# A change to a kernel

A Trainium2 kernel in raw Bass. Each change is traced through the code before it is run; then its result is given, and at the end why.

## The inputs

From the reference program:

~~~python
D_MODEL = 1024
BATCH = 1
SEQ = 256
DEPTH = 2
CHUNK = 64
N_META = 16
N_PAD = CHUNK - N_META
N_MIXERS = 2
RMS_EPS = 1e-6
L2_EPS = 1e-6
GDN_QK_HEADS = 8
GDN_V_HEADS = 16
GDN_HEAD_DIM = 128
GDN_CONV = 4
GDN_KEY_DIM = GDN_QK_HEADS * GDN_HEAD_DIM
GDN_VAL_DIM = GDN_V_HEADS * GDN_HEAD_DIM
GDN_QKV_DIM = 2 * GDN_KEY_DIM + GDN_VAL_DIM
GDN_IN = GDN_QKV_DIM + GDN_VAL_DIM + 2 * GDN_V_HEADS
ML_HEADS = 4
ML_QK_DIM = 128
ML_V_DIM = 256
ML_GATE_CAP = 15.0
ML_QK_TOT = ML_HEADS * ML_QK_DIM
ML_V_TOT = ML_HEADS * ML_V_DIM
ML_IN = 2 * ML_QK_TOT + 2 * ML_V_TOT + 2 * ML_HEADS
FFN_DIM = 2816
FFN_CONV = 3
N_GDN_LAYERS = (DEPTH + 1) // 2
N_ML_LAYERS = DEPTH // 2
CONV_WIDTH = 512
CONV_K = 3
SWA_HEADS = 8
SWA_KV_HEADS = 2
SWA_HEAD_DIM = 64
WINDOW = 128
SWA_BLOCK = 128
GLA_HEADS = 4
GLA_DK = 64
GLA_DV = 128
GLA_GATE_RANK = 16
GLA_GATE_TAU = 16.0
GLA_CHUNK = 64
MLA_HEADS = 4
MLA_Q_RANK = 256
MLA_KV_RANK = 128
MLA_NOPE = 64
MLA_ROPE = 32
MLA_V = 128
MLA_BLOCK = 128
def setup_inputs(seed=0):
    out = dict(first_inputs(seed))
    for name, value in second_inputs(seed + 1).items():
        if name != "x":
            out[name + "_2"] = value
    return out
def setup_inputs(seed=0):
    import zlib
    import numpy as np
    out = dict(_drawn_inputs(seed))
    spreads = {}
    factors = {'ev_sinks_2': 8.0,
     'od_gla_w_gate_2': 3.784,
     'od_gla_b_gate_2': 8.0,
     'od_gla_norm_g_2': 8.0,
     'od_mla_q_norm_g_2': 8.0,
     'od_mla_kv_norm_g_2': 8.0}
    for name, (base, spread) in spreads.items():
        noise = np.random.default_rng([zlib.crc32(name.encode()), seed]).standard_normal(out[name].shape)
        drawn = base * np.exp(spread * noise) if base else spread * noise
        out[name] = __import__('jax').numpy.asarray(drawn.astype(out[name].dtype))
    for name, factor in factors.items():
        out[name] = (out[name] * factor).astype(out[name].dtype)
    return out
~~~

## The kernel

This version passes the check below. Parts that the changes do not touch are left out, as marked.

~~~python
from contextlib import ExitStack
import numpy as np
import concourse.bass as bass
from concourse import mybir
from concourse.alu_op_type import AluOpType as ALU
F32 = mybir.dt.float32
F32R = mybir.dt.float32r
ACT = mybir.ActivationFunctionType
AX = mybir.AxisListType.X
P = 128
D = 1024
KC = D // P
N_META, SEQ = 16, 256
T1 = N_META + SEQ
T2 = SEQ
# ... lines 16 to 18 left out
GK, GV, GD = 8, 16, 128
# ... lines 20 to 36 left out
AHEAD = 3
# ... lines 38 to 93 left out
PHASES = [("gdn_in", "tiles", 48), ("gdn_out", "wide", 16), ("up0", "tiles", 44), ("down0", "wide", 22),
          ("ml_in", "tiles", 25), ("ml_out", "wide", 8), ("up1", "tiles", 44), ("down1", "wide", 22),
          ("ev_in", "tiles", 18), ("ev_out", "wide", 8), ("up2", "tiles", 44), ("down2", "wide", 22),
          ("od_in", "tiles", 17), ("od_out", "wide", 8), ("up3", "tiles", 44), ("down3", "wide", 22)]
FIRST_BLOCK, _n = {}, 0
for _name, _kind, _count in PHASES:
    FIRST_BLOCK[_name] = _n
    _n += _count
NBLOCKS = _n
COUNT = {n: c for n, _, c in PHASES}
def constants():
# ... lines 105 to 129 left out
    ang = (np.arange(T2, dtype=np.float32)[:, None] * freq[None]).T
# ... lines 131 to 142 left out
def lay_out(a):
# ... lines 144 to 148 left out
    def ffn(gate, up, down):
        both = np.stack([gate.reshape(D, FC, P), up.reshape(D, FC, P)], 2).reshape(D, 2 * f)
# ... lines 151 to 155 left out
    both = np.stack([values.reshape(D, 4, P), inputs.reshape(D, 4, P)], 2).reshape(D, 1024)
# ... lines 157 to 160 left out
    none = np.zeros((D, 48), np.float32)
# ... lines 162 to 164 left out
    mlg = np.zeros((D, P), np.float32)
# ... lines 166 to 181 left out
    def rows(v):
        return v.reshape(-1, P).T
    put("norm_w", rows(a["norm_w"].reshape(8, D)))
# ... lines 185 to 196 left out
    for name in ("ln_mix", "ln_ffn"):
        put(name, rows(np.stack([a[name + "_g_2"], a[name + "_b_2"]], 1).reshape(4, D)))
# ... lines 199 to 214 left out
    hs = np.concatenate([a["meta_tokens"], a["x"][0]], 0).T.reshape(KC, P, T1).transpose(1, 0, 2)
# ... lines 216 to 219 left out
def build(nc, stream, params, consts, mla, hs_in, out, table):
# ... lines 221 to 238 left out
    rs, rsr = shared("rs", [P, 2, T1], "rsr", [P, 2, T1])
# ... lines 240 to 253 left out
    def cn(name, rows=P, lo=0, cols=None):
# ... lines 255 to 263 left out
    block_used = sem("block_used")
# ... lines 265 to 283 left out
                sp.dma_start(raw[:, s, :], stream[(r + 1) * SLOTS + s]).then_inc(block_loaded[s], 16)
        for n in range(rounds * SLOTS, NBLOCKS):
            sp.wait_ge(block_split, n - SLOTS + 1)
            sp.dma_start(raw[:, n % SLOTS, :], stream[n]).then_inc(block_loaded[n % SLOTS], 16)
    def split_hi(act, n, i=0):
        s = n % SLOTS
        act.wait_ge(block_loaded[s], i * (16 * 8 // SLOTS) + 16 * (n // SLOTS + 1))
        if n >= SLOTS:
            act.wait_ge(block_used, i * 8 + (n - SLOTS + 1))
        nc.scalar.activation(whi[:, s, :], raw[:, s, :], ACT.Copy).then_inc(hi_split, 1)
    def split_lo(dve, n, i=0):
        s = n % SLOTS
        dve.wait_ge(hi_split, i * 8 + (n + 1))
# ... lines 297 to 302 stand in the diff
        if n >= 16:
            with engine.Fori(0, n // 8) as i:
                for j in range(8):
                    split(engine, b0 + j, i)
        for j in range(n // 8 * 8 if n >= 16 else 0, n):
            split(engine, b0 + j)
    def three(out_, slot, c, hi, lo, start, stop):
        w = slice(c * P, (c + 1) * P)
        nc.tensor.matmul(out_, whi[:, slot, w], hi, start=start, stop=False)
        nc.tensor.matmul(out_, whi[:, slot, w], lo, start=False, stop=False)
        return nc.tensor.matmul(out_, wlo[:, slot, w], hi, start=False, stop=stop)
    def pe_tiles(pe, phase, g0, name, count=None, meanwhile=lambda k: None):
        b0, n = FIRST_BLOCK[phase], count or COUNT[phase]
        T = width(phase)
        mm = nc.tensor.matmul
        for k in range(KC + 1):
            if k < KC:
                w = slice(k * P, (k + 1) * P)
                pe.wait_ge(*S("norm", "act").at(f"{name}_hi{k}"))
                for j in range(AHEAD):
# ... lines 323 to 326 left out
                    mm(o, whi[:, s, w], xs[:, k, 0:T], start=(k == 0), stop=False)
                    mm(o, wlo[:, s, w], xs[:, k, 0:T], start=False, stop=False)
            if k:
                meanwhile(k - 1)
                w = slice((k - 1) * P, k * P)
                pe.wait_ge(*S("norm", "dve").at(f"{name}_lo{k - 1}"))
                for j in range(AHEAD):
                    last = mm(rhs_out(g0 + j, phase), whi[:, (b0 + j) % SLOTS, w], xs[:, KC + k - 1, 0:T], start=False, stop=(k == KC))
                    if k == KC:
                        last.then_inc(block_used, 1)
        def tile(j, i=0):
# ... lines 338 to 340 left out
            for k in range(KC):
                last = three(rhs_out(g, phase), (b0 + j) % SLOTS, k, xs[:, k, 0:T], xs[:, KC + k, 0:T], k == 0, k == KC - 1)
            last.then_inc(block_used, 1)
        turns = (n - AHEAD) // 8
        if turns:
            with pe.Fori(0, turns) as i:
                for j in range(AHEAD, AHEAD + 8):
                    tile(j, i)
        for j in range(AHEAD + turns * 8, n):
            tile(j)
    def width(phase):
        if FIRST_BLOCK[phase] < FIRST_BLOCK["ev_in"]:
            return T1
        return TB if phase in ("up2", "od_in", "up3") else T2
    def rhs_out(g, phase):
        return bank[g % 8][:, 0:width(phase)]
    def wide_done(engine, phase, m):
        if m < 7:
            engine.wait_ge(*S("wide", "pe").at(f"{phase}_m{m}"))
        else:
            engine.wait_ge(block_used, used_after(phase))
    ML_HALF = 24
    def pe_wide(pe, phase, g0, ready, bank_ready=lambda pe, b: None):
# ... lines 364 to 388 stand in the diff
                rows(k)
    def pe_sum(pe, name, g, src, T):
        pe.wait_ge(bank_free, g + 1)
        for m in range(KC):
# ... lines 393 to 401 stand in the diff
        pe_sum(pe, name, g, lambda m: sq[:, m, :], T1)
    def pre_act(act, name, g, ready, meanwhile=lambda: None):
        for m in range(KC):
            ready(act, m)
            nc.scalar.activation(sq[:, m, :], hs[:, m, :], ACT.Square).then_inc(*S("norm", "act").mark(f"{name}_{m}"))
        meanwhile()
        act_scale(act, name, g, rs[:, 0, :], T1, D, eps_1)
        pre_act_hi(act, name)
    def pre_dve(dve, name, row):
        dve.wait_ge(*S("norm", "act").at(f"{name}_scale"))
        for m in range(KC):
            nc.vector.scalar_tensor_tensor(y[:, m, :], hs[:, m, :], pv("norm_w", row * KC + m), rs[:, 0, :],
                                           ALU.mult, ALU.mult).then_inc(*S("norm", "dve").mark(f"{name}_x{m}"))
# ... lines 415 to 426 left out
    def mix_dve(dve, name, src, n, ready):
        ready(dve)
        for k in range(n):
            T = src(k).shape[1]
            dve.wait_ge(*S("norm", "act").at(f"{name}_hi{k}"))
            nc.vector.tensor_tensor(hf[:, n + k, 0:T], src(k), hf[:, k, 0:T].bitcast(F32), ALU.subtract
# ... lines 433 to 438 left out
    def sums_pe(pe, name, src, g, parts, T):
        for m, first, last_one in parts:
# ... lines 441 to 444 left out
            last = nc.tensor.matmul(bank[g % 8][:, 0:T], ones, ap, start=first, stop=last_one)
# ... lines 446 to 455 left out
    def post_act(act, name, g, phase):
# ... lines 457 to 459 left out
        split_hi(act, used_after(phase) + AHEAD - 1)
        act.wait_ge(*S("norm", "pe").at(name))
        nc.scalar.activation(rs[:, 1, :], bank[g % 8][:, 0:T1], ACT.Ln, bias=eps_1, scale=1.0 / D).then_inc(*S("norm", "act").mark(f"{name}_ln"))
        act.wait_ge(*S("norm", "act").at(f"{name}_ln"))
        nc.scalar.activation(rs[:, 1, :], rs[:, 1, :], ACT.Exp, scale=-0.5).then_inc(*S("norm", "act").mark(f"{name}_scale"))
    def post_dve(dve, name, g, row, split):
# ... lines 466 to 475 left out
        for m in range(1, AHEAD + 2):
            scaled(m)
        split()
        for m in range(AHEAD + 2, KC):
# ... lines 480 to 483 left out
    def add_y(dve, name, m):
        v = S("norm", "dve")
        nc.vector.tensor_tensor(y[:, m, :], y[:, m, :], rs[:, 1, :], ALU.mult).then_inc(*v.mark(f"{name}_y{m}"))
        dve.wait_ge(*v.at(f"{name}_y{m}"))
        nc.vector.tensor_tensor(hs[:, m, :], hs[:, m, :], y[:, m, :], ALU.add).then_inc(*v.mark(f"{name}_h{m}"))
    def pair_sum(dve, name, m, T):
        v = S("norm", "dve")
        dve.wait_ge(*S("norm", "act").at(f"{name}_{m}"))
        nc.vector.tensor_tensor(sq[:, m, 0:T], sq[:, m - 1, 0:T], sq[:, m, 0:T], ALU.add).then_inc(*v.mark(f"{name}_pair{m}"))
    def pairs_in_wave(pe, name, g, T):
        def src(m):
            return "dve", f"{name}_pair{m}", sq[:, m, 0:T]
        def meanwhile(k):
            if k % 2 == 0 and k:
                sums_pe(pe, name, src, g, ((k - 1, k == 2, False),), T)
            if k == KC - 1:
                sums_pe(pe, name, src, g, ((KC - 1, False, True),), T)
        return meanwhile
    def next_dve(dve, post, name, row, phase):
        def lo(m):
            dve.wait_ge(*S("norm", "act").at(f"{name}_hi{m}"))
            nc.vector.scalar_tensor_tensor(xs[:, KC + m, :], hs[:, m, :], pv("norm_w", row * KC + m), xs[:, m, :].bitcast(F32),
                                           ALU.mult, ALU.subtract).then_inc(*S("norm", "dve").mark(f"{name}_lo{m}"))
        for m in range(KC):
            add_y(dve, post, m)
            if m:
                lo(m - 1)
            if m % 2 == 0 and m:
                pair_sum(dve, name, m - 1, T1)
# ... lines 513 to 518 stand in the diff
            nc.scalar.activation(xs[:, m, :], hs[:, m, :], ACT.Copy, scale=pv("norm_w", row * KC + m)).then_inc(*S("norm", "act").mark(f"{name}_hi{m}"))
# ... lines 520 to 526 stand in the diff
            nc.vector.tensor_tensor(xs[:, KC + m, 0:T2], X(m), xs[:, m, 0:T2].bitcast(F32), ALU.subtract
                                    ).then_inc(*S("norm", "dve").mark(f"{name}_lo{m}"))
        for m in range(KC):
            add_y(dve, post, m)
            if m:
                lo(m - 1)
        lo(KC - 1)
        split_lo(dve, fourth("ev_in"))
    def last_act(act, post, name):
        for m in range(KC):
            act.wait_ge(*S("norm", "dve").at(f"{post}_h{m}"))
            nc.scalar.activation(xs[:, m, 0:T2], X(m), ACT.Copy).then_inc(*S("norm", "act").mark(f"{name}_hi{m}"))
            if m == 4:
                split_hi(act, fourth("ev_in"))
# ... lines 541 to 563 left out
            i = loop.enter_context(engine.Fori(0, 5))
            if steps_:
                loop.enter_context(steps_.repeat(5))
            for j in range(4):
                pair(j, i, 0)
        for j in range(2):
            pair(j, None, 40)
    def ffn_tiles(f, g0, j, i, base):
        t = 2 * j + base
        if f < 2:
            lo = AT[f"ffn{f}"][0]
            W = par[:, lo:lo + 176].rearrange("p (t k) -> p t k", k=4)
            w = [W[:, i * 8 + (t + a) if i is not None else t + a, :] for a in range(2)]
# ... lines 577 to 596 stand in the diff
            else:
                for a in range(2):
                    wb = w_bias[:, 2 * j + a:2 * j + a + 1]
                    act.wait_ge(*v.at(f"u{f}_{base}_{j}{a}", i))
                    nc.scalar.activation(wb, tiles[a][0][:, T2:T2 + 1], ACT.Copy).then_inc(*st.mark(f"wb{f}_{base}_{j}{a}"))
# ... lines 602 to 608 stand in the diff
        T = T1 if f < 2 else T2
        dve.wait_ge(*S("norm", "act").at(f"pre{2 * f + 1}_scale" if f < 2 else f"ln{2 * f - 4}v_scale"))
        def pair(j, i, base):
            t, ii = base + 2 * j, 0 if i is None else i
            tiles = ffn_tiles(f, g0, j, i, base)
            def scaled(a):
                dve.wait_ge(block_used, ii * 8 + (b0 + t + a + 1))
# ... lines 616 to 631 stand in the diff
        def pair(j, i, base):
            ii = 0 if i is None else i
            k = base // 2 + j
            h = cv[:, 2 * j + 1, 0:T]
            hi = hf[:, k if i is None else i * 4 + k, 0:T]
            lo = hf[:, FC + k if i is None else i * 4 + (FC + k), 0:T]
            if f < 2:
                pool.wait_ge(*S("ffn", "act").at(f"silu{f}_{base}_{j}", i))
                nc.gpsimd.tensor_tensor(h, cv[:, 2 * j, 0:T], h, ALU.mult).then_inc(*st.mark(f"h{f}_{base}_{j}"))
                pool.wait_ge(*st.at(f"h{f}_{base}_{j}", i))
            else:
                pool.wait_ge(bank_free, ii * 8 + (8 + g0 + base + 2 * j + 2))
            nc.gpsimd.tensor_copy(hi, h).then_inc(*st.mark(f"hi{f}_{base}_{j}"))
# ... lines 645 to 653 left out
    for name, n in (("pre0", 1), ("gdn_g", 1), ("gdn_in", 32), ("gdn_out", 8), ("post0", 1), ("pre1", 1), ("up0", 44), ("down0", 8),
                    ("post1", 1), ("pre2", 1), ("ml_in", 13), ("ml_out", 8), ("post2", 1), ("pre3", 1), ("up1", 44),
                    ("down1", 8), ("post3", 1),
                    ("ev_in", 6), ("ev_out", 8), ("lm0", 1), ("lv0", 1), ("up2", 44), ("down2", 8), ("lm1", 1), ("lv1", 1),
                    ("od_in", 17), ("od_out", 8), ("lm2", 1), ("lv2", 1), ("up3", 44), ("down3", 8), ("lm3", 1), ("lv3", 1)):
        G[name] = _g
        _g += n
    def used_after(phase):
        return FIRST_BLOCK[phase] + COUNT[phase]
# ... lines 663 to 711 left out
    def gates_pe(pe, name, g, cols, base, width, T, rhs, ready):
        w = pv(base, 0, KC * width).rearrange("p (k n) -> p k n", k=KC)
        for n, (lo, m) in enumerate(cols):
            pe.wait_ge(bank_free, g + n + 1)
            for k in range(KC):
                if n == 0:
                    pe.wait_ge(*ready(k))
                last = nc.tensor.matmul(bank[(g + n) % 8][0:m, 0:T], w[:, k, lo:lo + m], rhs(k), start=(k == 0), stop=(k == KC - 1))
# ... lines 720 to 723 left out
        rows = lambda name: pv(name, rows=GROWS)
# ... lines 725 to 742 left out
    def gdn_squares_pool(pool):
        pl, c0 = S("gdn", "pool"), CONV0["gdn_in"]
        pool.wait_ge(*S("gates", "pe").at("gdn0"))
        for t in range(2 * GK):
            pool.wait_ge(conv_taken, 8 + c0 + t + 1)
            dst = (y, sq)[t // GK][:, t % GK, :]
            nc.gpsimd.tensor_tensor(dst, big[:, t, :], big[:, t, :], ALU.mult).then_inc(*pl.mark(f"sq{t}"))
# ... lines 750 to 753 left out
    def gdn_in_dve(dve):
        st_, g0, b0 = S("gin", "dve"), G["gdn_in"], FIRST_BLOCK["gdn_in"]
        dve.wait_ge(bank_free, 8 + g0)
        with dve.Fori(0, 4) as i, st_.repeat(4):
            for j in range(4):
                split_lo(dve, b0 + 2 * j + AHEAD, i)
                conv_rest(dve, st_, S("gin", "act"), f"c{j}", gdn_in_tiles(j, i), i, 4)
                split_lo(dve, b0 + 2 * j + AHEAD + 1, i)
    def gdn_in_act(act):
        st_, g0, b0, c0 = S("gin", "act"), G["gdn_in"], FIRST_BLOCK["gdn_in"], CONV0["gdn_in"]
        with act.Fori(0, 4) as i, st_.repeat(4):
            for j in range(4):
                split_hi(act, b0 + 2 * j + AHEAD, i)
                act.wait_ge(block_used, i * 8 + (b0 + 2 * j + 2))
# ... lines 768 to 770 left out
                split_hi(act, b0 + 2 * j + AHEAD + 1, i)
# ... lines 772 to 774 left out
    Z0 = FIRST_BLOCK["gdn_in"] + 2 * GK + GV
    def z_pe(pe, j):
# ... lines 777 to 784 left out
        last.then_inc(block_used, 1)
    def z_out_act(act, j):
        act.wait_ge(block_used, Z0 + j + 1)
        nc.scalar.activation(big[:, 32 + j, :], bank[3 + j % 2][:, 0:T1], ACT.Copy).then_inc(*S("gdn", "act").mark(f"z{j}"))
    def gdn_pe(pe):
# ... lines 790 to 849 left out
        for k in range(GK):
# ... lines 851 to 859 left out
            if k > 1:
                pe.wait_ge(*a_.at(f"D{k - 2}"))
# ... lines 862 to 1081 left out
    def gdn_act(act):
        m, v, a_, pl = S("gdn", "pe"), S("gdn", "dve"), S("gdn", "act"), S("gdn", "pool")
        A = nc.scalar.activation
        split = lambda j: split_hi(act, Z0 + j + AHEAD)
# ... lines 1086 to 1114 left out
        for k in range(GK):
# ... lines 1116 to 1121 left out
            for a in range(2):
                for c in (1, 2):
                    w = slice(256 * a + (c - 1) * P, 256 * a + c * P)
                    A(decay[k % 2][:, w], bank[EB[k % 2]][:, w], ACT.Exp, bias=col(bias, c, 2 * k + a)
                      ).then_inc(*a_.mark(f"D{k}" if (a, c) == (1, 2) else f"D{k}_{a}{c}"))
# ... lines 1127 to 1257 left out
    def gdn_dve(dve):
        m, v, a_, pl = S("gdn", "pe"), S("gdn", "dve"), S("gdn", "act"), S("gdn", "pool")
        tt, ts, stt = nc.vector.tensor_tensor, nc.vector.tensor_scalar, nc.vector.scalar_tensor_tensor
        split = lambda j: split_lo(dve, Z0 + j + AHEAD)
# ... lines 1262 to 1292 left out
        for k in range(GK):
            dve.wait_ge(*a_.at(f"D{k}"))
# ... lines 1295 to 1351 left out
        for q in range(4):
            w = slice(32 * q, 32 * q + 32)
            if q < 3:
                t_col = slice(32 * (q % 2), 32 * (q % 2) + 32)
                nc.vector.transpose(TD[w, :, t_col].rearrange("p n j -> p j n"), u_lane[w, :, :]).then_inc(*v.mark(f"T{q}"))
# ... lines 1357 to 1428 left out
    def gdn_pool(pool):
# ... lines 1430 to 1442 left out
        for k in range(GK):
            pool.wait_ge(*a_.at(f"D{k}"))
# ... lines 1445 to 1478 left out
    vt = work[:, 3640:4408].rearrange("p (b d) -> p b d", b=3)
    n_sq = [work[:, 5176 + s * T1:5176 + (s + 1) * T1] for s in range(2)]
    d_sq = work[:, 6424:6424 + T1]
    ML_FIRST = 13
    _b = lambda n: bank[(G["ml_in"] + n) % 8]
    ML_A, ML_B, ML_C, ML_D, ML_E, ML_F = (_b(n) for n in (5, 6, 7, 10, 11, 12))
    ml_bank = lambda t: _b(t) if t < ML_FIRST else _b(8 + (t - ML_FIRST) % 2)
    VB = [(ML_D, ML_E)] + [(ML_A, ML_B)] * (MH - 1)
    def ml_gates_act(act, split):
        g, s, v = G["ml_in"], S("ml", "act"), S("ml", "dve")
        A = nc.scalar.activation
        nc.scalar.preload_act_table_set(SIGMOID)
# ... lines 1491 to 1497 stand in the diff
        A(i_row, i_row, ACT.Identity, bias=pv("ml_ib", rows=MH)).then_inc(*s.mark("ib"))
        act.wait_ge(*s.at("fb"))
        A(f_row, f_row, ACT.Tanh, scale=1.0 / GATE_CAP).then_inc(*s.mark("tf"))
        act.wait_ge(*s.at("ib"))
        A(i_row, i_row, ACT.Tanh, scale=1.0 / GATE_CAP).then_inc(*s.mark("i"))
        nc.scalar.preload_act_table_set(LN_EXP)
        act.wait_ge(*s.at("tf"))
        A(s_row, f_row, ACT.Abs).then_inc(*s.mark("af"))
        act.wait_ge(*s.at("af"))
        A(s_row, s_row, ACT.Exp, scale=-GATE_CAP).then_inc(*s.mark("ef"))
        act.wait_ge(*s.at("ef"))
        A(s_row, s_row, ACT.Ln, bias=1.0).then_inc(*s.mark("lf"))
        split(2)
    def scan(dve, s, tag, src, other, op, T, meanwhile=lambda n: None):
        step, n = 1, 0
        while step < T:
            if n:
                dve.wait_ge(*s.at(f"{tag}{n - 1}"))
            nc.vector.tensor_tensor(other[..., step:T], src[..., step:T], src[..., 0:T - step], op).then_inc(*s.mark(f"{tag}{n}a"))
            nc.vector.tensor_copy(other[..., 0:step], src[..., 0:step]).then_inc(*s.mark(f"{tag}{n}"))
            src, other = other, src
            meanwhile(n)
            step, n = step * 2, n + 1
        dve.wait_ge(*s.at(f"{tag}{n - 1}"))
        return src
    def ml_product(dve, t):
        s = S("ml", "dve")
        dve.wait_ge(block_used, FIRST_BLOCK["ml_in"] + t + 1)
# ... lines 1526 to 1533 stand in the diff
        ts, stt, tt = nc.vector.tensor_scalar, nc.vector.scalar_tensor_tensor, nc.vector.tensor_tensor
        dve.wait_ge(*S("norm", "act").at("pre2_scale"))
# ... lines 1536 to 1542 stand in the diff
        dve.wait_ge(*s.at("minf"))
        tt(f_row, f_row, s_row, ALU.subtract).then_inc(*s.mark("logf"))
        ml_tile_dve(dve, 3)
        dve.wait_ge(*s.at("logf"))
        between = {2: 4, 6: 5}
        b = scan(dve, s, "b", f_row, t4_row, ALU.add, T1, lambda n: ml_tile_dve(dve, between[n]) if n in between else None)
        ml_tile_dve(dve, 6)
        stt(c_row, i_row, GATE_CAP, b, ALU.mult, ALU.subtract).then_inc(*s.mark("c"))
        nc.vector.tensor_copy(bsum_row, b).then_inc(*s.mark("bsum"))
        dve.wait_ge(*s.at("bsum"))
        nc.vector.tensor_copy(f_row, c_row).then_inc(*s.mark("c2"))
        dve.wait_ge(*s.at("c2"))
        between = {2: 7, 6: 8}
# ... lines 1556 to 1565 left out
    def ml_in_act(act):
        b0 = FIRST_BLOCK["ml_in"]
        ml_gates_act(act, lambda t: split_hi(act, b0 + t + TAIL))
        for t in range(3, 6):
            split_hi(act, b0 + t + TAIL)
# ... lines 1571 to 1574 left out
        for t in range(6, 13):
            split_hi(act, b0 + t + TAIL)
    def ml_tile_pe(pe, t):
        n = FIRST_BLOCK["ml_in"] + t
# ... lines 1579 to 1585 left out
        last.then_inc(block_used, 1)
# ... lines 1587 to 1663 left out
    def ml_act(act):
        m, v, a_ = S("ml", "pe"), S("ml", "dve"), S("ml", "act")
        A = nc.scalar.activation
        step = lambda t: split_hi(act, FIRST_BLOCK["ml_in"] + t + TAIL)
# ... lines 1668 to 1691 left out
        def scale(h):
# ... lines 1693 to 1695 left out
            A(rden, rden, ACT.Exp, scale=-0.5).then_inc(*a_.mark(f"rs{h}"))
# ... lines 1697 to 1723 left out
    def ml_dve(dve):
# ... lines 1725 to 1750 left out
        def scaled(h):
            dve.wait_ge(*a_.at(f"rs{h}"))
# ... lines 1753 to 1806 left out
    def ln_src(name):
        def src(m):
            return ("dve", f"{name}_ysum{YSUM - 1}", rs[:, 1, 0:T2]) if m == 0 else ("dve", f"{name}_y{m}", yt(m))
# ... lines 1810 to 1813 left out
                                                  (6, False, False), (7, False, True)), T2)
        keep_clock(pe, g + 1, 8)
    def ln_act(act, n, which, layer, phase):
        name, g, a_ = f"ln{n}", G[f"lm{n}"], S("norm", "act")
        gain, beta = (pv(which, (2 * layer + s) * KC, KC) for s in range(2))
        if phase:
            act.wait_ge(block_used, used_after(PHASE_BEFORE[phase]) - 1)
            nc.scalar.activation(xs[:, 0:KC, T2:TB], alone(beta, 2), ACT.Copy).then_inc(*a_.mark(f"{name}_bhi"))
        for m in range(KC):
            act.wait_ge(*S("norm", "dve").at(f"{name}_c{m}"))
            if phase:
                nc.scalar.activation(xs[:, m, 0:T2], yt(m), ACT.Copy, scale=gain[:, m:m + 1]).then_inc(*a_.mark(f"{name}_hi{m}"))
            nc.scalar.activation(sqt(m), yt(m), ACT.Square).then_inc(*a_.mark(f"{name}v_{m}"))
# ... lines 1827 to 1833 stand in the diff
        stt = nc.vector.scalar_tensor_tensor
        gain, beta = (pv(which, (2 * layer + s) * KC, KC) for s in range(2))
        total = rs[:, 1, 0:T2]
        for m in range(KC):
            wide_done(dve, wide, m)
            stt(yt(m), X(m), ALPHA, bank[(g - 8 + m) % 8][:, 0:T2], ALU.mult, ALU.add).then_inc(*st.mark(f"{name}_y{m}"))
            if 1 <= m < YSUM:
                dve.wait_ge(*st.at(f"{name}_y{m}"))
                if m > 1:
                    dve.wait_ge(*st.at(f"{name}_ysum{m - 1}"))
                nc.vector.tensor_tensor(total, yt(0) if m == 1 else total, yt(m), ALU.add).then_inc(*st.mark(f"{name}_ysum{m}"))
            if m == 1:
                nc.vector.memset(w_bias[:, 0:1], 0.0).then_inc(bank_free, 1)
# ... lines 1847 to 1856 left out
                ).then_inc(*st.mark(f"{name}_lo{m}"))
        dve.wait_ge(*S("norm", "pe").at(name + "m"))
        for m in range(KC):
            stt(yt(m), bank[g % 8][:, 0:T2], -1.0 / D, yt(m), ALU.mult, ALU.add).then_inc(*st.mark(f"{name}_c{m}"))
            if m == KC - 1:
                dve.wait_ge(*st.at(f"{name}_c{m}"))
                nc.vector.memset(w_bias[:, 0:1], 0.0).then_inc(bank_free, 1)
            if phase and m:
                lo(m - 1)
            if m % 2 == 0 and m:
                pair_sum(dve, name + "v", m - 1, T2)
        if phase:
            lo(KC - 1)
# ... lines 1870 to 1875 stand in the diff
        for m in range(KC):
            nc.vector.scalar_tensor_tensor(yt(m), yt(m), pv(which, 2 * layer * KC + m), rs[:, 0, 0:T2], ALU.mult, ALU.mult
                                           ).then_inc(*st.mark(f"ln{n}_g{m}"))
    def residual_act(act, n, which, layer):
        for m in range(KC):
            act.wait_ge(*S("norm", "dve").at(f"ln{n}_g{m}"))
            nc.scalar.activation(X(m), yt(m), ACT.Identity, bias=pv(which, (2 * layer + 1) * KC + m)).then_inc(*S("norm", "act").mark(f"ln{n}_x{m}"))
    PHASE_BEFORE = {"up2": "ev_out", "od_in": "down2", "up3": "od_out"}
    EV_FIRST = 6
    def ev_in_act(act):
        g0, b0 = G["ev_in"], FIRST_BLOCK["ev_in"]
        for t in range(EV_FIRST):
            split_hi(act, b0 + t + TAIL)
            act.wait_ge(block_used, b0 + t + 1)
            nc.scalar.activation(big[:, 12 + t, 0:T2], bank[(g0 + t) % 8][:, 0:T2], ACT.Copy).then_inc(bank_free, 1)
    OD_KINDS = [(ACT.Identity, 0.125)] * 2 + [(ACT.Identity, 1.0)] * 6 + [(ACT.Silu, 1.0)] * 4 + [(ACT.Identity, 1.0)] * 5
    def od_in_act(act):
# ... lines 1893 to 1899 stand in the diff
            nc.scalar.activation(big[:, t, 0:T2], bk[:, 0:T2], fn, scale=scale, bias=wb).then_inc(bank_free, 1)
    def od_in_dve(dve):
        g0, b0, v = G["od_in"], FIRST_BLOCK["od_in"], S("od", "dve")
        dve.wait_ge(*S("norm", "act").at("ln1v_scale"))
        for t in range(COUNT["od_in"]):
# ... lines 1905 to 1911 stand in the diff
    probs = work[:, 0:2048]
    ptr = work[:, 2048:4096]
    st8 = lambda k: work[:, 4096 + 8 * k:4104 + 8 * k]
    qrot = [work[0:96, 4160 + h * T2:4160 + (h + 1) * T2] for h in range(4)]
    krot = [work[0:96, 5184 + h * T2:5184 + (h + 1) * T2] for h in range(4)]
    spare = big[:, 18:24, :].rearrange("p a b -> p (a b)")
    vmla = spare[:, 0:1024].rearrange("p (b d) -> p b d", b=2)
    vswa = spare[:, 1024:1280].rearrange("p (b d) -> p b d", b=2)
    krr, tmp96 = work[0:96, 6208:6464], work[0:96, 6464:6720]
    def halves(U):
        return range(U // 2), range(U // 2, U)
    def attn_pe(pe, ph, units, vtok, meanwhile=lambda n: None):
        m, v, a_ = S(ph, "pe"), S(ph, "dve"), S(ph, "act")
        mm = nc.tensor.matmul
        U = len(units)
        for n in range(QB):
# ... lines 1928 to 1935 left out
            meanwhile(2 * n)
# ... lines 1937 to 1945 left out
            meanwhile(2 * n + 1)
# ... lines 1947 to 1954 left out
    def attn_act(act, ph, U, sink, slot, meanwhile=lambda n: None):
        m, v, a_ = S(ph, "pe"), S(ph, "dve"), S(ph, "act")
        A = nc.scalar.activation
        for n in range(QB):
# ... lines 1959 to 1967 left out
            meanwhile(2 * n)
# ... lines 1969 to 1972 left out
            meanwhile(2 * n + 1)
# ... lines 1974 to 1976 left out
    def attn_dve(dve, ph, U, scale, mask, sink, meanwhile=lambda n: None):
        m, v, a_ = S(ph, "pe"), S(ph, "dve"), S(ph, "act")
        ts, stt, tt = nc.vector.tensor_scalar, nc.vector.scalar_tensor_tensor, nc.vector.tensor_tensor
        for n in range(QB):
# ... lines 1981 to 1989 left out
            for us in halves(U):
# ... lines 1991 to 1994 left out
                if sink:
                    tt(mx, mx, pv("sinks", 0, 8)[:, w], ALU.max).then_inc(*v.mark(f"ms{n}_{us[0]}"))
                    dve.wait_ge(*v.at(f"ms{n}_{us[0]}"))
                    tt(es, pv("sinks", 0, 8)[:, w], mx, ALU.subtract).then_inc(*v.mark(f"es{n}_{us[0]}"))
                ts(ng, mx, -1.0, None, ALU.mult).then_inc(*v.mark(f"e{n}_{us[0]}"))
            meanwhile(2 * n)
# ... lines 2001 to 2012 left out
            meanwhile(2 * n + 1)
# ... lines 2014 to 2054 left out
    def ev_tile_pe(pe, j):
        n = FIRST_BLOCK["ev_in"] + j
# ... lines 2057 to 2063 left out
        last.then_inc(block_used, 1)
# ... lines 2065 to 2091 left out
    def even_act(act):
        v, m, a_ = S("swa", "dve"), S("swa", "pe"), S("swa", "act")
        A = nc.scalar.activation
        b0 = FIRST_BLOCK["ev_in"]
        def tile(j):
            split_hi(act, b0 + j + TAIL)
            if j < 14 and j % 2 == 0:
                act.wait_ge(block_used, b0 + j + 1)
# ... lines 2100 to 2145 left out
    def even_dve(dve):
        v, m, a_, e = S("swa", "dve"), S("swa", "pe"), S("swa", "act"), S("ev", "dve")
        ts, stt, tt = nc.vector.tensor_scalar, nc.vector.scalar_tensor_tensor, nc.vector.tensor_tensor
        b0 = FIRST_BLOCK["ev_in"]
        mask, sinks = cn("swa_mask"), pv("sinks", 0, 8)
        def tile(j):
            split_lo(dve, b0 + j + TAIL)
            if j < 14 and j % 2:
                z = cv[:, (j - 7) // 2, 0:T2]
                dve.wait_ge(block_used, b0 + j + 1)
                dve.wait_ge(*S("ev", "act").at(f"tile{j - 1}"))
                tt(z, z, bank[5][:, 0:T2], ALU.mult).then_inc(*e.mark(f"tile{j}"))
            if j >= 14:
                dve.wait_ge(block_used, b0 + j + 1)
# ... lines 2160 to 2169 left out
        def masked(j):
# ... lines 2171 to 2184 left out
            tt(mx, mx, sk, ALU.max).then_inc(*v.mark(f"ms{j}"))
            dve.wait_ge(*v.at(f"ms{j}"))
# ... lines 2187 to 2243 left out
    def gla_scores_pe(pe, parts):
        mm = nc.tensor.matmul
        for part in parts:
# ... lines 2247 to 2249 left out
            for h in range(4):
# ... lines 2251 to 2258 left out
                elif part == PH:
# ... lines 2260 to 2277 left out
    def gla_keys_dve(dve, parts):
        v, tt = S("gla", "dve"), nc.vector.tensor_tensor
        b = LB_SUM
        for part in parts:
# ... lines 2282 to 2288 left out
            else:
                n = part - PH
                size = 64 << n
                for t in range(2):
                    halves = b[:, t, :].rearrange("p (n two k) -> p n two k", two=2, k=size)
                    r = halves[:, :, 0, size - 1].unsqueeze(2).to_broadcast([P, T2 // (2 * size), size])
                    for dst, half in ((KP[n], 0), (QP[n], 1)):
                        tt(dst[:, t, :].rearrange("p (n k) -> p n k", k=size), halves[:, :, half, :], r, ALU.subtract
# ... lines 2297 to 2310 left out
        last = mm(bank[4][:, 0:T2], ones, csq[2], start=True, stop=True)
# ... lines 2312 to 2327 left out
    def odd_act(act):
# ... lines 2329 to 2351 left out
        for h in range(4):
            act.wait_ge(*m.at(f"ss{h}"))
            A(gs[h], bank[3 + h][:, 0:T2], ACT.Ln, scale=1.0 / 128, bias=eps_1).then_inc(*a_.mark(f"l{h}"))
# ... lines 2355 to 2389 left out
    def odd_pool(pool):
# ... lines 2391 to 2396 left out
        for part in range(PH + 2):
# ... lines 2398 to 2402 left out
            for t in range(2):
                for dst, src, half in ((KP[part - PH], 2, 0), (QP[part - PH], 0, 1)):
                    d = dst[:, t, :].rearrange("p (n k) -> p n k", k=size)
# ... lines 2406 to 2410 left out
    crs = [cv[:, 7, 0:T2], rs[:, 1, 0:T2]]
# ... lines 2412 to 2438 left out
    def mla_norm_act(act):
# ... lines 2440 to 2442 left out
        for n, name in enumerate(("q", "kv")):
            A(crs[n], bank[3 + n][:, 0:T2], ACT.Ln, scale=1.0 / (256, 128)[n], bias=eps_1).then_inc(*a_.mark(f"l{name}"))
# ... lines 2445 to 2490 left out
    eps_1 = con_eps[:, 0:1]
    eps_o = con_eps[:, 1:2]
    eps_ln = con_eps[:, 2:3]
# ... lines 2494 to 2507 left out
    def _(pool):
        nc.gpsimd.memset(con_eps[:, 2:3], LN_EPS).then_inc(*S("init", "pool").mark("epsln"))
        nc.gpsimd.memset(con_eps[:, 0:1], RMS_EPS).then_inc(*S("init", "pool").mark("eps"))
# ... lines 2511 to 2520 left out
    def _(act):
        act.wait_ge(hs_loaded, 16)
        act.wait_ge(*S("init", "pool").at("epsq"))
        nc.scalar.preload_act_table_set(LN_EXP)
        pre_act(act, "pre0", G["pre0"], lambda act, m: None, lambda: [split_hi(act, n) for n in range(AHEAD)])
        act.wait_ge(loaded, 32)
        gdn_gates_act(act)
        nc.scalar.preload_act_table_set(SILU)
        gdn_in_act(act)
        nc.scalar.preload_act_table_set(LN_EXP)
        gdn_act(act)
        gdn_mix_act(act)
        split_all(act, split_hi, "gdn_out", 0, COUNT["gdn_out"] - 1)
        nc.scalar.preload_act_table_set(LN_EXP)
        post_act(act, "post0", G["post0"], "gdn_out")
# ... lines 2536 to 2542 stand in the diff
        ml_in_act(act)
        ml_act(act)
        split_all(act, split_hi, "ml_out", 1, COUNT["ml_out"] - 2)
        nc.scalar.preload_act_table_set(LN_EXP)
        post_act(act, "post2", G["post2"], "ml_out")
# ... lines 2548 to 2554 stand in the diff
        ev_in_act(act)
        nc.scalar.preload_act_table_set(LN_EXP)
        even_act(act)
        split_all(act, split_hi, "ev_out", 1)
        nc.scalar.preload_act_table_set(LN_EXP)
        ln_act(act, 0, "ln_mix", 0, 'up2')
# ... lines 2561 to 2567 stand in the diff
        act.dma_start(MLAW, mla).then_inc(mla_loaded, 16)
        nc.scalar.preload_act_table_set(SILU)
        od_in_act(act)
        residual_act(act, 1, "ln_ffn", 0)
        nc.scalar.preload_act_table_set(LN_EXP)
        odd_act(act)
        mix_act(act, "od", mix2, 8, odd_done)
        split_all(act, split_hi, "od_out", 1)
        nc.scalar.preload_act_table_set(LN_EXP)
        ln_act(act, 2, "ln_mix", 1, 'up3')
# ... lines 2578 to 2584 stand in the diff
    @block.vector
    def _(dve):
        nc.vector.memset(rs[:, 0, 0:1], 0.0).then_inc(bank_free, 8)
        nc.vector.memset(rs[:, 1, 0:1], 0.0).then_inc(conv_taken, 8)
        dve.wait_ge(loaded, 32)
        for n in range(AHEAD):
            split_lo(dve, n)
        pre_dve(dve, "pre0", 0)
        gdn_gates_dve(dve)
        gdn_in_dve(dve)
        gdn_dve(dve)
        gdn_mix_dve(dve)
        split_all(dve, split_lo, "gdn_out", 0, COUNT["gdn_out"] - 1)
# ... lines 2598 to 2604 stand in the diff
        ml_dve(dve)
        split_all(dve, split_lo, "ml_out", 1, COUNT["ml_out"] - 2)
# ... lines 2607 to 2613 stand in the diff
        even_dve(dve)
        split_all(dve, split_lo, "ev_out", 1, COUNT["ev_out"] - 2)
# ... lines 2616 to 2622 stand in the diff
        mix_dve(dve, "od", mix2, 8, odd_done)
        split_all(dve, split_lo, "od_out", 1, COUNT["od_out"] - 2)
# ... lines 2625 to 2631 stand in the diff
    def _(pe):
        pe.wait_ge(loaded, 32)
        pre_pe(pe, "pre0", G["pre0"])
        gates_pe(pe, "gdn", G["gdn_g"], ((0, GROWS),), "gdn_gates", GROWS, T1, xk, lambda k: S("norm", "dve").at(f"pre0_x{k}"))
        pe_tiles(pe, "gdn_in", G["gdn_in"], "pre0", 32)
        gdn_pe(pe)
        in_wave = lambda name: pairs_in_wave(pe, name, G[name], T1)
        ln_wave = lambda n: pairs_in_wave(pe, f"ln{n}v", G[f"lv{n}"], T2)
        pe_wide(pe, "gdn_out", G["gdn_out"], mix_ready("gdn"), gdn_banks_read)
        post_pe(pe, "post0", G["post0"])
        pe_tiles(pe, "up0", G["up0"], "pre1", None, in_wave("pre1"))
        pe_wide(pe, "down0", G["down0"], ffn_ready(0))
# ... lines 2644 to 2646 left out
        pe_wide(pe, "ml_out", G["ml_out"], mix_ready("ml"), ml_banks_read)
        post_pe(pe, "post2", G["post2"])
        pe_tiles(pe, "up1", G["up1"], "pre3", None, in_wave("pre3"))
        pe_wide(pe, "down1", G["down1"], ffn_ready(1))
# ... lines 2651 to 2656 left out
        pe_wide(pe, "down2", G["down2"], ffn_ready(2))
# ... lines 2658 to 2663 left out
        pe_wide(pe, "down3", G["down3"], ffn_ready(3))
# ... lines 2665 to 2669 left out
def kernel(**inputs):
# ... lines 2671 to 2681 left out
    return np.ascontiguousarray(result.reshape(P, KC, T2).transpose(2, 1, 0).reshape(1, T2, D))
~~~

## The check

Each version is built for the chip and then run in the instruction-level simulator with its race detector on. The run must end, and the outputs must be finite and agree with the reference within bounds. A version can fail by a data race, a semaphore race, a deadlock, NaN or inf, wrong values, a read of memory that it has not written, or a refusal by the build. The simulator fills memory that was never written with NaN and refuses most reads of bytes that still belong to an earlier tile.

## Change 1, to the kernel above

~~~diff
--- before.py
+++ after.py
@@ -297,6 +297,8 @@
         nc.vector.tensor_tensor(wlo[:, s, :], raw[:, s, :], whi[:, s, :].bitcast(F32), ALU.subtract).then_inc(block_split, 1)
     def fourth(phase):
         return FIRST_BLOCK[phase] + AHEAD
+    def fifth(phase):
+        return FIRST_BLOCK[phase] + AHEAD + 1
     def split_all(engine, split, phase, lo=0, count=None):
         b0 = FIRST_BLOCK[phase] + AHEAD + lo
         n = min(count or COUNT[phase] - lo, NBLOCKS - b0)
@@ -364,25 +366,32 @@
         b0, n = FIRST_BLOCK[phase], COUNT[phase]
         T = T1 if b0 < FIRST_BLOCK["ev_in"] else T2
         up = ML_HALF if phase == "ml_out" else 0
-        def rows(k, i=None):
+        def rows(k, i=None, ms=range(8)):
             at = k if i is None else i * 8 + k
             lo = n + k if i is None else i * 8 + (n + k)
             pe.wait_ge(block_split, (0 if i is None else i * 8) + (b0 + k + 1))
             ready(pe, k, i)
-            for m in range(8):
+            for m in ms:
                 if k == 0 and i is None:
                     pe.wait_ge(bank_free, g0 + m + 1)
                     bank_ready(pe, (g0 + m) % 8)
                 last = three(rhs_out(g0 + m, phase), (b0 + k) % SLOTS, m, hf[:, up + at, 0:T], hf[:, up + lo, 0:T], k == 0, k == n - 1)
                 if i is None and k == n - 1 and m < 7:
                     last.then_inc(*S("wide", "pe").mark(f"{phase}_m{m}"))
-            last.then_inc(block_used, 1)
+            if ms[-1] == 7:
+                last.then_inc(block_used, 1)
         if n == 22:
             rows(0)
             with pe.Fori(0, 2) as i:
                 for k in range(1, 9):
                     rows(k, i)
             for k in range(17, 22):
+                rows(k)
+        elif phase == "ml_out":
+            for ms in (range(5), range(5, 8)):
+                for k in range(2):
+                    rows(k, None, ms)
+            for k in range(2, n):
                 rows(k)
         else:
             for k in range(n):
@@ -393,9 +402,10 @@
             pe.wait_ge(*S("norm", "act").at(f"{name}_{m}"))
             last = nc.tensor.matmul(bank[g % 8][:, 0:T], ones, src(m), start=(m == 0), stop=(m == KC - 1))
         last.then_inc(*S("norm", "pe").mark(name))
-    def act_scale(act, name, g, dst, T, count, eps):
+    def act_scale(act, name, g, dst, T, count, eps, meanwhile=lambda: None):
         act.wait_ge(*S("norm", "pe").at(name))
         nc.scalar.activation(dst, bank[g % 8][:, 0:T], ACT.Ln, bias=eps, scale=1.0 / count).then_inc(bank_free, 1)
+        meanwhile()
         act.wait_ge(bank_free, 8 + g + 1)
         nc.scalar.activation(dst, dst, ACT.Exp, scale=-0.5).then_inc(*S("norm", "act").mark(f"{name}_scale"))
     def pre_pe(pe, name, g):
@@ -513,6 +523,7 @@
         lo(KC - 1)
         pair_sum(dve, name, KC - 1, T1)
         split_lo(dve, fourth(phase))
+        split_lo(dve, fifth(phase))
     def next_act(act, post, name, row, g, phase):
         for m in range(KC):
             act.wait_ge(*S("norm", "dve").at(f"{post}_h{m}"))
@@ -520,7 +531,7 @@
             nc.scalar.activation(sq[:, m, :], hs[:, m, :], ACT.Square).then_inc(*S("norm", "act").mark(f"{name}_{m}"))
             if m == 4:
                 split_hi(act, fourth(phase))
-        act_scale(act, name, g, rs[:, 0, :], T1, D, eps_1)
+        act_scale(act, name, g, rs[:, 0, :], T1, D, eps_1, meanwhile=lambda: split_hi(act, fifth(phase)))
     def last_dve(dve, post, name):
         def lo(m):
             dve.wait_ge(*S("norm", "act").at(f"{name}_hi{m}"))
@@ -577,20 +588,20 @@
         else:
             w = [None] * 2
         return [(bank[(g0 + t + a) % 8], 2 * j + a, w[a]) for a in range(2)]
-    TAIL = 4
+    TAIL, FFN_TAIL = 4, 5
     w_bias = head_v[:, 0:8]
     def ffn_act(act, f, g0):
         st, v, b0, c0 = S("ffn", "act"), S("ffn", "dve"), FIRST_BLOCK[f"up{f}"], CONV0[f"up{f}"]
         def pair(j, i, base):
             t, ii = base + 2 * j, 0 if i is None else i
             tiles = ffn_tiles(f, g0, j, i, base)
-            split_hi(act, b0 + t + TAIL, ii)
+            split_hi(act, b0 + t + FFN_TAIL, ii)
             act.wait_ge(conv_taken, ii * 8 + (c0 + t + 2))
             if f < 2:
                 for a in range(2):
                     act.wait_ge(*v.at(f"u{f}_{base}_{j}{a}", i))
                     conv_first(st, f"f{f}_{base}_{j}", tiles, 3, a)
-                split_hi(act, b0 + t + 1 + TAIL, ii)
+                split_hi(act, b0 + t + 1 + FFN_TAIL, ii)
                 act.wait_ge(bank_free, ii * 8 + (8 + g0 + t + 2))
                 o = cv[:, 2 * j, :]
                 nc.scalar.activation(o, o, ACT.Silu).then_inc(*st.mark(f"silu{f}_{base}_{j}"))
@@ -602,7 +613,7 @@
                     if a == 0:
                         act.wait_ge(*st.at(f"wb{f}_{base}_{j}0", i))
                         nc.scalar.activation(cv[:, 2 * j, 0:T2], tiles[0][0][:, 0:T2], ACT.Silu, bias=wb).then_inc(*st.mark(f"silu{f}_{base}_{j}"))
-                        split_hi(act, b0 + t + 1 + TAIL, ii)
+                split_hi(act, b0 + t + 1 + FFN_TAIL, ii)
         pairs(act, pair, st)
     def ffn_dve(dve, f, g0):
         st, a_, b0 = S("ffn", "dve"), S("ffn", "act"), FIRST_BLOCK[f"up{f}"]
@@ -616,16 +627,16 @@
                 u = tiles[a][0][:, 0:T]
                 nc.vector.tensor_tensor(u, u, rs[:, 0, 0:T], ALU.mult).then_inc(*st.mark(f"u{f}_{base}_{j}{a}"))
             scaled(0)
-            split_lo(dve, b0 + t + TAIL, ii)
+            split_lo(dve, b0 + t + FFN_TAIL, ii)
             scaled(1)
             if f < 2:
                 conv_rest(dve, st, a_, f"f{f}_{base}_{j}", tiles, i, 3)
-                split_lo(dve, b0 + t + 1 + TAIL, ii)
+                split_lo(dve, b0 + t + 1 + FFN_TAIL, ii)
             else:
-                split_lo(dve, b0 + t + 1 + TAIL, ii)
                 dve.wait_ge(*a_.at(f"wb{f}_{base}_{j}1", i))
                 nc.vector.scalar_tensor_tensor(cv[:, 2 * j + 1, 0:T2], tiles[1][0][:, 0:T2], w_bias[:, 2 * j + 1:2 * j + 2], cv[:, 2 * j, 0:T2],
                                                ALU.add, ALU.mult).then_inc(bank_free, 2)
+                split_lo(dve, b0 + t + 1 + FFN_TAIL, ii)
         pairs(dve, pair, st)
     def ffn_pool(pool, f, g0):
         st, T = S("ffn", "pool"), T1 if f < 2 else T2
@@ -1491,7 +1502,6 @@
         act.wait_ge(block_used, FIRST_BLOCK["ml_in"] + 1)
         A(i_row, bank[g % 8][0:MH, 0:T1], ACT.Copy).then_inc(*s.mark("row_i"))
         A(f_row, bank[g % 8][32:32 + MH, 0:T1], ACT.Copy).then_inc(bank_free, 1)
-        split(0)
         split(1)
         act.wait_ge(*v.at("row_f"))
         A(f_row, f_row, ACT.Identity, bias=pv("ml_fb", rows=MH)).then_inc(*s.mark("fb"))
@@ -1526,8 +1536,7 @@
         nc.vector.tensor_tensor(big[:, ML_TILES[t - 1], :], ml_bank(t)[:, 0:T1], rs[:, 0, :], ALU.mult
                                 ).then_inc(*((bank_free, 1) if t < ML_FIRST else s.mark(f"tile{t}")))
     def ml_tile_dve(dve, t):
-        if t:
-            ml_product(dve, t)
+        ml_product(dve, t)
         split_lo(dve, FIRST_BLOCK["ml_in"] + t + TAIL)
     def ml_gates_dve(dve):
         s, a_ = S("ml", "dve"), S("ml", "act")
@@ -1536,7 +1545,7 @@
         dve.wait_ge(bank_free, 8 + G["ml_in"] + 1)
         tt(i_row, i_row, rs[0:MH, 0, :], ALU.mult).then_inc(*s.mark("row_i"))
         tt(f_row, f_row, rs[0:MH, 0, :], ALU.mult).then_inc(*s.mark("row_f"))
-        for t in range(3):
+        for t in range(1, 3):
             ml_tile_dve(dve, t)
         dve.wait_ge(*a_.at("lf"))
         ts(f_row, f_row, GATE_CAP, 0.0, ALU.mult, ALU.min).then_inc(*s.mark("minf"))
@@ -1827,7 +1836,7 @@
             if phase and m == 4:
                 split_hi(act, fourth(phase))
         act.wait_ge(bank_free, 8 + g + 1)
-        act_scale(act, name + "v", g + 1, rs[:, 0, 0:T2], T2, D, eps_ln)
+        act_scale(act, name + "v", g + 1, rs[:, 0, 0:T2], T2, D, eps_ln, meanwhile=lambda: split_hi(act, fifth(phase)) if phase else None)
     def ln_dve(dve, n, which, layer, phase, wide, split):
         name, g = f"ln{n}", G[f"lm{n}"]
         st, a_ = S("norm", "dve"), S("norm", "act")
@@ -1870,6 +1879,7 @@
         pair_sum(dve, name + "v", KC - 1, T2)
         if phase:
             split_lo(dve, fourth(phase))
+            split_lo(dve, fifth(phase))
     def residual_dve(dve, n, which, layer):
         st = S("norm", "dve")
         dve.wait_ge(*S("norm", "act").at(f"ln{n}v_scale"))
@@ -1893,7 +1903,8 @@
         g0, b0, a_, v = G["od_in"], FIRST_BLOCK["od_in"], S("od", "act"), S("od", "dve")
         for t, (fn, scale) in enumerate(OD_KINDS):
             bk, wb = bank[(g0 + t) % 8], w_bias[:, t % 8:t % 8 + 1]
-            split_hi(act, b0 + t + TAIL)
+            if t:
+                split_hi(act, b0 + t + TAIL)
             act.wait_ge(*v.at(f"u{t}"))
             nc.scalar.activation(wb, bk[:, T2:T2 + 1], ACT.Copy, scale=scale).then_inc(*a_.mark(f"wb{t}"))
             act.wait_ge(*a_.at(f"wb{t}"))
@@ -1905,7 +1916,8 @@
             u = bank[(g0 + t) % 8][:, 0:T2]
             dve.wait_ge(block_used, b0 + t + 1)
             nc.vector.tensor_tensor(u, u, rs[:, 0, 0:T2], ALU.mult).then_inc(*v.mark(f"u{t}"))
-            split_lo(dve, b0 + t + TAIL)
+            if t:
+                split_lo(dve, b0 + t + TAIL)
             if t == 8:
                 residual_dve(dve, 1, "ln_ffn", 0)
     QB = 2
@@ -2536,7 +2548,7 @@
         next_act(act, "post0", "pre1", 2, G["pre1"], "up0")
         nc.scalar.preload_act_table_set(SILU)
         ffn_act(act, 0, G["up0"])
-        split_all(act, split_hi, "down0", 1, COUNT["down0"] - 2)
+        split_all(act, split_hi, "down0", 2, COUNT["down0"] - 3)
         nc.scalar.preload_act_table_set(LN_EXP)
         post_act(act, "post1", G["post1"], "down0")
         next_act(act, "post1", "pre2", 4, G["pre2"], "ml_in")
@@ -2548,7 +2560,7 @@
         next_act(act, "post2", "pre3", 6, G["pre3"], "up1")
         nc.scalar.preload_act_table_set(SILU)
         ffn_act(act, 1, G["up1"])
-        split_all(act, split_hi, "down1", 1, COUNT["down1"] - 2)
+        split_all(act, split_hi, "down1", 2, COUNT["down1"] - 3)
         nc.scalar.preload_act_table_set(LN_EXP)
         post_act(act, "post3", G["post3"], "down1")
         last_act(act, "post3", "b2")
@@ -2561,7 +2573,7 @@
         nc.scalar.preload_act_table_set(SILU)
         ffn_act(act, 2, G["up2"])
         residual_act(act, 0, "ln_mix", 0)
-        split_all(act, split_hi, "down2", 1)
+        split_all(act, split_hi, "down2", 2)
         nc.scalar.preload_act_table_set(LN_EXP)
         ln_act(act, 1, "ln_ffn", 0, 'od_in')
         act.wait_ge(block_used, used_after("down2"))
@@ -2578,7 +2590,7 @@
         nc.scalar.preload_act_table_set(SILU)
         ffn_act(act, 3, G["up3"])
         residual_act(act, 2, "ln_mix", 1)
-        split_all(act, split_hi, "down3", 1)
+        split_all(act, split_hi, "down3", 2)
         nc.scalar.preload_act_table_set(LN_EXP)
         ln_act(act, 3, "ln_ffn", 1, None)
         residual_act(act, 3, "ln_ffn", 1)
@@ -2598,7 +2610,7 @@
         post_dve(dve, "post0", G["post0"], 1, lambda: split_lo(dve, used_after("gdn_out") + AHEAD - 1))
         next_dve(dve, "post0", "pre1", 2, "up0")
         ffn_dve(dve, 0, G["up0"])
-        split_all(dve, split_lo, "down0", 1, COUNT["down0"] - 2)
+        split_all(dve, split_lo, "down0", 2, COUNT["down0"] - 3)
         post_dve(dve, "post1", G["post1"], 3, lambda: split_lo(dve, used_after("down0") + AHEAD - 1))
         next_dve(dve, "post1", "pre2", 4, "ml_in")
         ml_gates_dve(dve)
@@ -2607,7 +2619,7 @@
         post_dve(dve, "post2", G["post2"], 5, lambda: split_lo(dve, used_after("ml_out") + AHEAD - 1))
         next_dve(dve, "post2", "pre3", 6, "up1")
         ffn_dve(dve, 1, G["up1"])
-        split_all(dve, split_lo, "down1", 1, COUNT["down1"] - 2)
+        split_all(dve, split_lo, "down1", 2, COUNT["down1"] - 3)
         post_dve(dve, "post3", G["post3"], 7, lambda: split_lo(dve, used_after("down1") + AHEAD - 1))
         last_dve(dve, "post3", "b2")
         split_all(dve, split_lo, "ev_in", 1, EV_FIRST)
@@ -2616,7 +2628,7 @@
         ln_dve(dve, 0, "ln_mix", 0, 'up2', "ev_out", lambda: split_lo(dve, used_after("ev_out") + AHEAD - 1))
         ffn_dve(dve, 2, G["up2"])
         residual_dve(dve, 0, "ln_mix", 0)
-        split_all(dve, split_lo, "down2", 1, COUNT["down2"] - 2)
+        split_all(dve, split_lo, "down2", 2, COUNT["down2"] - 3)
         ln_dve(dve, 1, "ln_ffn", 0, 'od_in', "down2", lambda: split_lo(dve, used_after("down2") + AHEAD - 1))
         od_in_dve(dve)
         odd_dve(dve)
@@ -2625,7 +2637,7 @@
         ln_dve(dve, 2, "ln_mix", 1, 'up3', "od_out", lambda: split_lo(dve, used_after("od_out") + AHEAD - 1))
         ffn_dve(dve, 3, G["up3"])
         residual_dve(dve, 2, "ln_mix", 1)
-        split_all(dve, split_lo, "down3", 1)
+        split_all(dve, split_lo, "down3", 2)
         ln_dve(dve, 3, "ln_ffn", 1, None, "down3", lambda: split_lo(dve, used_after("down3") + AHEAD - 1))
         residual_dve(dve, 3, "ln_ffn", 1)
     @block.tensor
~~~

### Trace

1. Hunks in order.
- `fifth(phase)` is added: first block + 4.
- `pe_wide` `rows` gains `ms`. `ml_out` runs k = 0, 1 over m 0..4, then m 5..7. `block_used` is raised only if `ms[-1] == 7`.
- `act_scale` gains `meanwhile` between Ln and Exp (rs, bank_free).
- `next_dve`/`next_act` and `ln_dve`/`ln_act` also split `fifth`.
- FFN splits move from +4 to `FFN_TAIL` = 5. For f >= 2 the second split moves later on both engines.
- `ml_in` and `od_in` drop the split for t = 0.
- `split_all` for the four downs starts one block later, with count one less.

2. Is every block still split once and in order? `hi_split` and `block_split` are plain counts, so a hole or a repeat would break them.
- up0: `post_*` gives up0+2, then `fourth` +3 and `fifth` +4. Pair t = 0 splits +5 and +6. Middle t = 20 gives +25 and +26. Last t = 42 gives +47 and +48, which are down+3 and down+4 (44 tiles).
- `split_all(..., "down0", 2, COUNT - 3)` starts at down+3+2 = down+5. Its n = 19: 16 in two loop trips, then j = 16, 17, 18, ending at down+23 = next+1. `used_after + AHEAD - 1` is next+2, then +3 and +4. The chain is whole.

3. Other phase ends.
- down2 on ACT: default count 22 - 2 = 20, down+5 to down+24 = od_in+2. On DVE: 19 blocks to od_in+1, and the `ln_dve` lambda adds +2. They agree.
- down3: `n = min(20, NBLOCKS - b0)` with b0 = down3+5 gives 17 on both engines: 16 looped, one after, ending at the last block. The same sum gave 18 before.
- ml_in: `fifth` is ml_in+4 = t 0 + TAIL. ACT drops `split(0)` and DVE runs `range(1, 3)`. The `if t` guard only skipped t = 0, now never called. The next blocks are +5 on both.
- od_in: the same, with t = 0 skipped on both. Last is 16 + 4 = 20 = od_out+3, and `split_all(..., "od_out", 1)` starts at +4.
- ev_in, gdn_in, ev_out and ml_out keep their splits. `last_act` and `last_dve` split only `fourth("ev_in")`, and ACT's `ev_in_act` starts at +4, as does DVE's `split_all(..., "ev_in", 1, EV_FIRST)`.

4. SLOTS is left out. The tightest value consistent with three wave blocks plus `fourth` is 4, taken here; a larger value only loosens the waits. Block n then waits `block_used >= n - 3`.

5. Can `fifth` deadlock in `next_act`? It waits for block_used first+1, raised by the PE wave at k == KC. That wave needs `hi0..7` (ACT, issued before), `lo7` (DVE, before its `fourth`) and pair 7. DVE issues `lo(KC - 1)` and `pair_sum(..., KC - 1)` before either split. The PE's last norm sum stands in `meanwhile(7)`, ahead of the final wave matmuls, and does not wait for ACT's Ln. DVE's `split_lo(fifth)` waits only for hi. No cycle.

6. Does the wave need the bank that Ln frees? Take up0 with g0: pre1 is g0-1, post0 g0-2, gdn_out g0-10..g0-3. The wave's previous bank users are g0-8..g0-6, gdn_out banks. In any case Ln raises `bank_free` before `meanwhile()` runs. The Exp still waits on 8+g+1, and the next DVE freeing work waits for `_scale`.

7. `ln_act`: the same layout, with `_lo` and the variance pairs issued before the DVE splits. With phase None the lambda does nothing. ACT's Copy needs no other table set: the Trainium skill's page on ScalarE activation LUTs says copy is in every set.

8. FFN, f < 2, middle pair t. ACT's `split_hi(b0+t+5)` waits for tile t+1; the second split, b0+t+6, waits for tile t+2. Tile t+2 needs block b0+t+2 split, long done, and the bank of tile t-6, freed earlier. DVE's `split_lo(b0+t+5)` comes after `scaled(0)` and needs only ACT's start-of-pair split. No loop forms.

9. FFN, f < 2, last pair t = 42. The first split, down+3, waits for tile 43. The second, down+4, waits for down block 0, so `rows(0)` must finish inside ACT's last pair. `rows(0)` waits for bank_free g0+1..g0+8, all eight up banks, tiles 42 and 43 included. Who frees those? ACT's later `wait_ge(bank_free, 8 + g0 + t + 2)` before Silu shows that the frees do not depend on that Silu; DVE's `conv_rest` frees them, and needs the `conv_first` of both halves, which stand before the second split. DVE's own `split_lo(down+4)` is after `conv_rest`. So the frees arrive.

10. `rows(0)` also calls `ready(pe, 0, None)`. The last pair's pool work waits for ACT's Silu, behind the split. If `ffn_ready` asked at k = 0 for the final pair this would hang. The body of `ffn_ready` is left out; the call takes k and i, and pair 0 wrote hf row 0 trips earlier. The printed lines give no such wait.

11. f >= 2, t = 42. ACT runs wb0, Silu, wb1, then the split at the dedented level, once per pair. DVE waits for `wb..1`, runs the multiply with `then_inc(bank_free, 2)`, and only then `split_lo`. Had either stayed at its old place, `rows(0)` would want two banks held by a stalled engine. As written the frees precede both waits. `conv_taken` for this pair depends on older pool work. Afterwards `residual_act` waits on DVE, whose `split_lo(down+4)` is already released.

12. `ml_out` order: k0 m0-4, k1 m0-4, k0 m5-7, k1 m5-7, k2..7. Each m owns one bank (272 fp32 = 1088 bytes), with start at k == 0 in each, so another group's start clears nothing; the Trainium skill's PSUM page limits the clear to that bank. k0 precedes k1 for every m. The waits for banks m 5..7 still come at their k == 0 matmul.

13. `block_used` rises twice, at k0 and k1 of the second set, in block order. Both blocks stay resident: block 4 waits for used ml_out+1. Does `ready` for k = 1 before used(0) cycle? ACT's ml steps reach ml_in+28 = ml_out+3, which needs only ml_in's 25 blocks. ml_out+4 is split after `ml_act`. `ml_out_m{m}` marks are made only at k == 7, once per m. Repeated `ready` and split waits are thresholds and harmless.

14. ML gates: DVE marks row_f before tiles 1 and 2; its `split_lo` of +6 waits for ACT's `split(2)` at the end, and ACT waits for nothing from DVE beyond row_f on printed lines. No cycle.

15. Memory: hi is overwritten only after block_used; lo follows `hi_split`; raw reload follows `block_split`. Earlier splits keep these waits. No new operand or buffer appears.

16. Weighing: no fault is found. The riskiest new access is the down+4 split inside the last FFN pair; it is closed by `conv_rest` standing before it and by `then_inc(bank_free, 2)` preceding `split_lo`. The residual risk is the unseen `ffn_ready`. The forecast is a pass.

Verdict before the run: it passes the check (chance of passing: 88 in 100).

### Result

The version passed the check. It also gave the right result on a Trainium2 chip.

## Why change 1 passed

A near version deadlocked:

~~~text
DeadlockException: Deadlock detected!
simulate(): machine quiescent with 29 timeline(s) still parked — deadlock:
  core 0 I-13208: parked on SemWait { wait: SyncWait { sync_type: semaphore, id: 110, ant_name: Some("bank_free"), wait_mode: sem_ge_imm, wait_value: Some(241), wait_reg: None }, receive_overhead_ns: 29 }
  core 0 I-15618: parked on SemWait { wait: SyncWait { sync_type: semaphore, id: 108, ant_name: Some("block_split"), wait_mode: sem_ge_reg, wait_value: None, wait_reg: Some("SP_tmp_98") }, receive_overhead_ns: 0 }
[cut]
~~~

From that version to this one:

~~~diff
--- before.py
+++ after.py
@@ -614,5 +614,5 @@
                         act.wait_ge(*st.at(f"wb{f}_{base}_{j}0", i))
                         nc.scalar.activation(cv[:, 2 * j, 0:T2], tiles[0][0][:, 0:T2], ACT.Silu, bias=wb).then_inc(*st.mark(f"silu{f}_{base}_{j}"))
-                        split_hi(act, b0 + t + 1 + FFN_TAIL, ii)
+                split_hi(act, b0 + t + 1 + FFN_TAIL, ii)
         pairs(act, pair, st)
     def ffn_dve(dve, f, g0):
@@ -634,8 +634,8 @@
                 split_lo(dve, b0 + t + 1 + FFN_TAIL, ii)
             else:
-                split_lo(dve, b0 + t + 1 + FFN_TAIL, ii)
                 dve.wait_ge(*a_.at(f"wb{f}_{base}_{j}1", i))
                 nc.vector.scalar_tensor_tensor(cv[:, 2 * j + 1, 0:T2], tiles[1][0][:, 0:T2], w_bias[:, 2 * j + 1:2 * j + 2], cv[:, 2 * j, 0:T2],
                                                ALU.add, ALU.mult).then_inc(bank_free, 2)
+                split_lo(dve, b0 + t + 1 + FFN_TAIL, ii)
         pairs(dve, pair, st)
     def ffn_pool(pool, f, g0):
~~~

The risky place is the last pair of the f >= 2 FFN, t = 42. With `FFN_TAIL` = 5 its second split is block 42 + 1 + 5 = 48 of the phase, the fifth block of the down phase. With SLOTS taken as 4 (its value is left out), `act.wait_ge(block_used, ...)` then needs the first down block used. PE's `rows(0)` raises that only after `pe.wait_ge(bank_free, g0 + m + 1)` for all eight banks, those of tiles 42 and 43 included. DVE's `.then_inc(bank_free, 2)` frees those two.

In the near version ACT split before making the second `wb` mark, and DVE called `split_lo`, which waits for `hi_split`, before its freeing instruction. That closes a circle: ACT waits for PE, PE for DVE, DVE for ACT. The message fits. With G counted from 0 (start left out), down2 begins at 234, so 241 is m = 6, the bank of up2's tile 42. The `block_split` waiter is likely the loader.

Now ACT makes both `wb` marks before the split, and DVE frees before `split_lo`. The rule comes from the code: no engine may wait on a block of PE's next phase before doing its part in freeing the banks that PE needs up to that block. The older kernel was protected by `TAIL` = 4: its last split was the fourth down block, which needed only tile 43 used.

The trace in hindsight. The forecast was right. Step 11 decided it: it placed both splits after the work that frees the banks, and said that either old place would stall `rows(0)`, as the near version's run bears out for both together; each alone is not run. One phrase there is false: "the frees precede both waits". DVE's free precedes only DVE's `split_lo`; ACT's split follows its `wb` marks, and nothing orders the free before ACT's wait. Step 4 took SLOTS as 4, step 9 credited the frees to the left-out `conv_rest`, and step 10 rested on the left-out `ffn_ready`. The pass settles that neither deadlocks here; the result on the chip agrees. It does not print SLOTS.

To carry over. When a prefetch is moved one block further ahead, recount the last trip: if its slot wait now needs the next phase's first block, check that each engine does its part in freeing that block's PSUM banks before it waits.
